# A change to a kernel

A Trainium2 kernel in Tile. Each change is traced through the code before it is run; then its result is given, and at the end why.

## The inputs

From the reference program:

~~~python
D_MODEL = 1024
BATCH = 1
SEQ = 256
DEPTH = 2
N_HEADS = 16
HEAD_DIM = D_MODEL // N_HEADS
D_FF = 4 * D_MODEL
N_A_LAYERS = DEPTH // 2
N_B_LAYERS = DEPTH - N_A_LAYERS
MOBA_BLOCK = 256
MOBA_TOPK = 3
MOBA_Q_CHUNK = 16
FOX_Q_BLOCK = 128
RMS_EPS = 1e-6
NEG_INF = -1e30
DEPTH_2 = 1
EXPAND = 2
D_MIX = EXPAND * D_MODEL
D_SSD = D_MIX // 2
D_MLA = D_MIX - D_SSD
SSD_HEAD_DIM = 64
SSD_HEADS = D_SSD // SSD_HEAD_DIM
SSD_GROUPS = 2
SSD_HPG = SSD_HEADS // SSD_GROUPS
SSD_STATE = 128
CONV_WIDTH = 4
CHUNK = 128
MLA_HEADS = 8
QK_NOPE = 64
QK_ROPE = 32
QK_DIM = QK_NOPE + QK_ROPE
V_HEAD = D_MLA // MLA_HEADS
Q_LORA = 384
KV_LORA = 256
ROPE_THETA = 10000.0
Q_BLOCK = 128
D_FF_2 = 2816
N_MOD = 9
EPS = 1e-6
D_CONV = D_SSD + 2 * SSD_GROUPS * SSD_STATE
IN_WIDTHS = (D_SSD, D_SSD, SSD_GROUPS * SSD_STATE, SSD_GROUPS * SSD_STATE,
             SSD_HEADS, Q_LORA, KV_LORA, QK_ROPE)
D_IN_PROJ = sum(IN_WIDTHS)
IN_SPLITS = tuple(int(v) for v in np.cumsum(IN_WIDTHS)[:-1])
def setup_inputs(seed=0):
    out = dict(first_inputs(seed))
    for name, value in second_inputs(seed + 1).items():
        if name != "x":
            out[name + "_2"] = value
    return out
def setup_inputs(seed=0):
    import zlib
    import numpy as np
    out = dict(_drawn_inputs(seed))
    spreads = {}
    factors = {'attn_norm': 8.0,
     'kv_norm': 8.0,
     'mlp_norm': 3.275,
     'final_norm': 2.708,
     'conv_b_2': 7.442,
     'd_skip_2': 7.442,
     'ssd_norm_w_2': 3.302,
     'q_norm_w_2': 8.0,
     'kv_norm_w_2': 3.142,
     'mla_norm_w_2': 3.257,
     'norm_ffn2_2': 3.438}
    for name, (base, spread) in spreads.items():
        noise = np.random.default_rng([zlib.crc32(name.encode()), seed]).standard_normal(out[name].shape)
        drawn = base * np.exp(spread * noise) if base else spread * noise
        out[name] = __import__('jax').numpy.asarray(drawn.astype(out[name].dtype))
    for name, factor in factors.items():
        out[name] = (out[name] * factor).astype(out[name].dtype)
    return out
~~~

## The kernel

This version passes the check below. Parts that the changes do not touch are left out, as marked.

~~~python
import math
from contextlib import ExitStack
import concourse.bass as bass
import concourse.tile as tile
from concourse import mybir
from concourse._compat import with_exitstack
from concourse.bass_isa import ReduceOp
F32 = mybir.dt.float32
F32R = mybir.dt.float32r
I32 = mybir.dt.int32
AF = mybir.ActivationFunctionType
OP = mybir.AluOpType
AX = mybir.AxisListType
S = 256
D = 1024
H = 16
NEG = -1e30
EPS = 1e-6
TP = 128
F2 = 2816
D_CONV = 1536
INV_FREQ = [10000.0 ** (-i / 16.0) for i in range(16)]
@with_exitstack
def kernel_body(ctx: ExitStack, tc: tile.TileContext, a: dict, out: bass.AP):
    nc = tc.nc
    PE, ACT, DVE, POOL = nc.tensor, nc.scalar, nc.vector, nc.gpsimd
    def pool(name, bufs, **kw):
        return ctx.enter_context(tc.tile_pool(name=name, bufs=bufs, **kw))
    WB, RB = 5, 5
    const = pool("const", 1)
    rawp = pool("rawp", RB)
    whp = pool("whp", WB)
    res = pool("res", 1)
    b4 = pool("b4", 5)
    s2 = pool("s2", 3)
    adap = pool("adap", 2)
    tiny = pool("tiny", 18)
    trp = pool("trp", 4)
    cbp = pool("cbp", 3)
    dram = pool("dram", 1, space=bass.MemoryType.DRAM)
    psa = pool("psa", 4, space=bass.MemoryType.PSUM)
    psm = pool("psm", 4, space=bass.MemoryType.PSUM)
    ctx.enter_context(tc.manual_schedule())
    def acc_ps(shape=(TP, 512)):
        return psa.tile(list(shape), F32, tag="acc", name="acc")
    def mm_ps(shape=(TP, 512)):
        return psm.tile(list(shape), F32, tag="mm", name="mm")
    BUFS = {"x": 4, "q": 12, "m": 10, "ra": 3, "rb": 6, "pr": 3, "pT": 4, "gm": 3, "rr": 1}
    def sb(tag, shape=(TP, 512), dt=F32, name=None):
        return s2.tile(list(shape), dt, tag=tag, name=name or tag, bufs=BUFS[tag])
    def big(shape=(TP, D), name="b", dt=F32):
        return b4.tile(list(shape), dt, tag="b", name=name)
    def tt(shape, name="t", dt=F32):
        return tiny.tile(list(shape), dt, tag="t", name=name)
    def f(ap):
        return ap.bitcast(F32)
    def tok(t):
        return slice(t * TP, (t + 1) * TP)
    def cols(s):
        return slice(s * 512, (s + 1) * 512)
    sides = []
    def start(gen):
        s = [gen, 1]
        sides.append(s)
        return s
    def advance(s):
        try:
            s[1] = next(s[0]) or 1
        except StopIteration:
            sides.remove(s)
    def tick():
        for s in list(sides):
            s[1] -= 1
            if s[1] <= 0:
                advance(s)
    def finish(*some):
        while any(s in sides for s in some):
            for s in some:
                if s in sides:
                    advance(s)
    def after_all(*some):
        while any(s in sides for s in some):
            yield 1
    plan = []
    ready = {}
    at = {"dma": 0, "prep": 0, "live": 0}
# ... lines 87 to 104 left out
    def load_ahead(most=RB):
        while at["dma"] < min(len(plan), at["prep"] + most):
            e = plan[at["dma"]]
            if e[0] is None:
                j, half, kk = e[1:]
                raw = rawp.tile([TP, 2, 512], F32, tag="raw", name="raw")
                src = a["w_ada_2"][0, kk * 256:(kk + 1) * 256, j * D + half * 512:j * D + half * 512 + 512]
            else:
                w, r, m, c0, n = e[:5]
                raw = rawp.tile([TP, m, n], F32, tag="raw", name="raw")
# ... lines 115 to 123 left out
    def prepare():
        i = at["prep"]
        raw, e = ready.pop(i), plan[i]
# ... lines 127 to 131 left out
        if e[6]:
            ready[i] = []
            for k in range(m):
                hi, lo = pair("q", (TP, n))
                ACT.copy(hi, raw[:, k])
                DVE.tensor_tensor(lo, raw[:, k], f(hi), op=OP.subtract)
                ready[i].append((hi, lo))
# ... lines 139 to 141 left out
        else:
            hi = whp.tile([TP, m, n], F32R, tag="wh", name="wh")
            lo = whp.tile([TP, m, n], F32R, tag="wl", name="wl")
        if gain is None:
            ACT.copy(hi, raw)
            (POOL if i in on_pool else DVE).tensor_tensor(lo, raw, f(hi), op=OP.subtract)
        else:
# ... lines 149 to 169 left out
    def done(i):
        ready.pop(i)
        if not (plan[i][6] or plan[i][7]):
            at["live"] -= 1
    def by_t(xT, t):
        return [(x[0][:, j, tok(t)], x[1][:, j, tok(t)]) for x in xT for j in range(4)]
    def part(p, xs, ws, first, last):
        for n, ((xh, xl), (wh, wl)) in enumerate(zip(xs, ws)):
            PE.matmul(p, lhsT=xh, rhs=wh, start=first and n == 0, stop=False)
            PE.matmul(p, lhsT=xh, rhs=wl, start=False, stop=False)
            PE.matmul(p, lhsT=xl, rhs=wh, start=False, stop=last and n == len(ws) - 1)
    def by_token(idx, xs, ps, first=True, last=True, token_first=False, after=None, before=None):
        at_k = [sum(plan[i][2] for i in idx[:n]) for n in range(len(idx))]
        order = [(n, t) for t in range(2) for n in range(len(idx))] if token_first else \
            [(n, t) for n in range(len(idx)) for t in range(2)]
        for n, t in order:
# ... lines 186 to 190 left out
            if t == 1:
                done(idx[n])
            if after is not None and n == len(idx) - 1:
                after(t)
            tick()
    def by_feature(idx, xT, ps, before=None):
# ... lines 197 to 213 left out
    def pair(tag, shape=(TP, 512)):
        return sb(tag, shape, F32R, tag + "h"), sb(tag, shape, F32R, tag + "l")
    def split(hi, lo, src):
        ACT.copy(hi, src)
        DVE.tensor_tensor(lo, src, f(hi), op=OP.subtract)
    def transposed_into(hi, lo, blocks):
        p = mm_ps((TP, len(blocks), TP))
        for j, b in enumerate(blocks):
            PE.transpose(p[:, j, :], b, ident)
        split(hi, lo, p)
    def blocks(x, n=4):
        return [x[:, k * TP:(k + 1) * TP] for k in range(n)]
    def transposed(bl, tag):
        hi, lo = pair(tag, (TP, len(bl), TP))
        transposed_into(hi, lo, bl)
        return [(hi[:, j, :], lo[:, j, :]) for j in range(len(bl))]
    def new_xT():
        return [pair("x", (TP, 4, S)) for _ in range(2)]
    def into_xT(xT, t, s, bl):
        if not xT:
            xT += new_xT()
        hi, lo = xT[s]
        transposed_into(hi[:, :, tok(t)], lo[:, :, tok(t)], bl)
    def hidden_part(q):
        hi, lo = pair("m", (TP, 2, S))
        split(hi, lo, q)
        return [(hi[:, j, :], lo[:, j, :]) for j in range(2)]
    def by_block(hT):
        return lambda t: [(x[:, tok(t)], y[:, tok(t)]) for x, y in hT]
    def square_sum(ss, i, x, n):
        junk = sb("ra", name="junk")
        ACT.activation(out=junk[:, 0:x.shape[1]], in_=x, func=AF.Square, scale=n ** -0.5, accum_out=ss[:, i:i + 1])
    def mean_square(parts, n, eps=EPS):
        ss = tt((TP, 2), "ss")
        for i, x in enumerate(parts):
            square_sum(ss, i, x, n)
        return total(ss, len(parts), eps)
    def total(ss, n, eps):
        v = tt((TP, 1), "v")
        if n == 2:
            POOL.tensor_scalar(v, ss[:, 0:1], ss[:, 1:2], eps, op0=OP.add, op1=OP.add)
        else:
            POOL.tensor_scalar(v, ss[:, 0:1], eps, None, op0=OP.add)
        return v
    def rsqrt(v):
        y = tt((TP, 1), "y")
        POOL.tensor_tensor(y, v, minus_half, op=OP.pow)
        return y
    def warm(func):
        ACT.activation(out=tt((TP, 1), "warm"), in_=minus_half, func=func)
    def halves(x):
        return [x[:, 0:512], x[:, 512:1024]]
    def row_bc(src, n, dst, queue=None):
        (queue or nc.gpsimd).dma_start(dst, src.unsqueeze(0).to_broadcast([TP, n]))
        return dst
# ... lines 269 to 282 left out
    ident = const.tile([TP, TP], F32)
    POOL.memset(ident, 0.0)
    POOL.affine_select(out=ident, in_=ident, pattern=[[-1, TP]], compare_op=OP.not_equal,
                       fill=1.0, base=0, channel_multiplier=1)
    minus_half = const.tile([TP, 1], F32)
    POOL.memset(minus_half, -0.5)
    h = [res.tile([TP, D], F32, name=f"h{t}") for t in range(2)]
    def columns(n, parts, queue):
        rows = sb("ra", (TP, TP), name="rows")
        r = 0
        for src in parts:
            m = src.shape[0]
            queue.dma_start(rows[r:r + m, :], src)
            r += m
        c = const.tile([TP, n], F32, name=f"cols{n}")
        p = mm_ps((TP, n))
        PE.transpose(p, rows[0:n, :], ident[0:n, 0:n])
        DVE.tensor_copy(c, p)
        return c
    def col_list(c, i, n):
        return [c[:, i + k:i + k + 1] for k in range(n)]
    def keep_warm(n):
        p = mm_ps((TP, TP))
        for _ in range(n):
            PE.transpose(p, ident, ident)
# ... lines 308 to 311 left out
    cols1 = const.tile([TP, 24], F32)
    cols2 = const.tile([TP, 89], F32)
    g_mlp = [col_list(cols1, 0, 8), col_list(cols1, 8, 8)]
    g_kv = col_list(cols1, 16, 8)
    def plan_attention(qkv, w_o):
        ids = {}
        for g in range(2):
            for n in ((2, 0, 1) if g == 0 else (0, 1, 2)):
                w, c0, gain = qkv[n]
                ids["qkv"[n], g] = slab(w, 0, 8, c0 + g * 512, 512, gain)
        for g in range(2):
            for s in range(2):
                ids["o", g, s] = slab(w_o, g * 512, 4, s * 512, 512)
        return ids
    def first_slabs(w, c0, n):
        return slab(w, 0, 6, c0, n, m=2, early=3)
    def plan_hidden(ups, w_down, cuts, rate, after=0, ahead=None, following=None):
        up, down = [], []
        for j in range(len(cuts) + 1):
# ... lines 331 to 344 left out
    MLP_CUTS = [(j * 512, 512) for j in range(8)]
    FFN_CUTS = [(0, 512), (2560, 256)] + [(j * 512, 512) for j in range(1, 5)]
# ... lines 347 to 356 left out
    X = {"dt": first["X"] + slab(w_in, 6 * TP, 2, 2560, 400), "ckv": slab(w_in, 0, 8, 2960, 288, m=2),
# ... lines 358 to 379 left out
    ones = const.tile([TP, TP], F32)
    POOL.memset(ones, 1.0)
    upper = const.tile([TP, TP], F32)
    POOL.affine_select(out=upper, in_=ones, pattern=[[1, TP]], compare_op=OP.is_ge,
                       fill=0.0, base=0, channel_multiplier=-1)
    after = const.tile([TP, TP], F32)
    POOL.affine_select(out=after, in_=ones, pattern=[[-1, TP]], compare_op=OP.is_gt,
                       fill=0.0, base=0, channel_multiplier=1)
    dist = const.tile([TP, S], F32)
    POOL.iota(dist, pattern=[[-1, S]], base=TP, channel_multiplier=1, allow_small_or_imprecise_dtypes=True)
    POOL.affine_select(out=dist, in_=dist, pattern=[[-1, S]], compare_op=OP.is_ge, fill=1e32,
                       base=TP, channel_multiplier=1)
    mask = const.tile([TP, S], F32)
    POOL.memset(mask, 0.0)
    POOL.affine_select(out=mask, in_=mask, pattern=[[-1, S]], compare_op=OP.is_ge, fill=NEG,
                       base=TP, channel_multiplier=1)
    ada = {}
    def ada_begin(n):
        acc = adap.tile([TP, 512], F32, tag="ada", name="ada")
        for q in range(2):
            i = 2 * n + q
            ACT.mul(acc[:, q * 256:(q + 1) * 256], b_ada, ident[:, i:i + 1])
        return acc
    def ada_step(raw, j, half, kk):
        n = 2 * j + half
        if kk == 0:
            if half == 0:
                ada[j] = dram.tile([1, D], F32, name=f"mod{j}")
# ... lines 408 to 422 left out
    def modulation(j):
        m = big(name="mod")
        nc.sync.dma_start(m, ada[j].to_broadcast([TP, D]))
        def gain():
            for s in range(2):
                g = row_bc(norm2[j // 3][cols(s)], 512, sb("rb", name="gn"), nc.sync)
                yield 6
                DVE.scalar_tensor_tensor(out=m[:, cols(s)], in0=m[:, cols(s)], scalar=1.0, in1=g,
                                         op0=OP.add, op1=OP.mult)
        if j % 3 == 1:
            start(gain())
        return m
    BY_HALF = (0, 0), (1, 0), (0, 1), (1, 1)
    PACE = [(3, 1, 3, 3, 8), (2, 1, 2, 4, 1), (3, 2, 3, 6, 2)]
    def attention(halves_, scores, biased, values, put, ready_v=lambda: True, pace=None, give=None):
        sc, pT = {}, {}
        spacing, waits = pace[0], pace[1:]
# ... lines 440 to 443 left out
            pr = sb("pr", (TP, nh, (t + 1) * TP))
# ... lines 445 to 460 left out
            o = sb("pT", (TP, nh * (t + 1), TP))
# ... lines 462 to 472 left out
        def weigh(i, o_T, rs):
            t, nh = halves_[i][:2]
            vs = values(i)
            o = mm_ps((TP, nh, vs[0][0].shape[1]))
            for j in range(nh):
                for kb in range(t + 1):
                    PE.matmul(o[:, j, :], lhsT=o_T[:, j * (t + 1) + kb, :], rhs=vs[j][kb], start=kb == 0, stop=kb == t)
            put(i, o, rs)
# ... lines 481 to 499 left out
    HALVES = [(0, 4, 0, 0), (0, 4, 0, 1), (1, 2, 0, 0), (1, 2, 0, 1), (1, 2, 4, 0), (1, 2, 4, 1)]
    def heads_attention(g, q, k, v, bias, mixT):
        mix = [None, None]
        def head(i, j):
            return HALVES[i][2] + HALVES[i][3] + 2 * j
        def scores(i):
# ... lines 506 to 517 left out
            return {i: got[0], i + 1: got[1]}
        def biased(i, pr, sc):
            t, nh = HALVES[i][:2]
            if bias is None:
# ... lines 522 to 528 left out
            for j in range(nh):
                hd = 8 * g + head(i, j)
                DVE.scalar_tensor_tensor(out=pr[:, j, :], in0=sc[:, j, :], scalar=bias["query"][:, t, hd:hd + 1], in1=mk,
                                         op0=OP.add, op1=OP.add)
        def give(i, pT):
            t, nh, h0, _ = HALVES[i]
            o = mm_ps((TP, nh, TP))
# ... lines 536 to 547 left out
        def run():
            yield 3
            yield from attention(HALVES, scores, biased, None, None, lambda: len(v) == 2, PACE[g], give)
# ... lines 551 to 553 left out
        def before(t, k):
            finish(chains[t][k // 4])
# ... lines 556 to 563 left out
                y = sb("ra", (TP, TP), name="rstdb")
# ... lines 565 to 570 left out
            r = sb("rr", (TP, S), name="rrow")
# ... lines 572 to 578 left out
            def before0(t, k):
                if g == 0:
                    before(t, k)
                    if t == 1 and second:
                        second.pop()()
                    if t == 1 and k == 4:
                        rt.append(start(roots(ps, v)))
                        if layer == 1:
                            start_bias()
            by_token(ids["v", g], lambda t: by_t(xT, t), ps, before=before0,
                     after=lambda t: g and evacuate(t, ps, v))
        def evacuate(t, ps, v):
            o = sb("q", name="vtok")
            ACT.mul(o, ps[t], rstd[t])
            v.append(o)
        def queries(n, g, before=()):
            ps = [acc_ps((TP, 2, S)) for _ in range(2)]
            by_feature(ids[n, g], xT, ps)
            finish(*before)
            got = []
            for p in ps:
                o = sb("q", (TP, 2, S), name=n + "T")
                DVE.scalar_tensor_tensor(out=o, in0=p, scalar=0.125 if n == "q" else 1.0,
                                         in1=rrow[0].unsqueeze(1).to_broadcast([TP, 2, S]), op0=OP.mult, op1=OP.mult)
                got.append(o)
            return got
# ... lines 605 to 609 left out
        def start_bias():
            fb.append(start(forget_bias(xT, rstd, bias)))
# ... lines 612 to 623 left out
        def last_mix(t):
            while len(mixT[1][t]) < 4:
                advance(chain1)
            return mixT[1][t]
        def update(t, s):
            DVE.tensor_tensor(h[t][:, cols(s)], acc[t][s], h[t][:, cols(s)], op=OP.add)
            next_chain(t, s)
        token_first([ids["o", 1, s] for s in range(2)], last_mix, acc, False, update, BY_HALF)
    def one_tile(ids, xs, acc, s):
        def products(t):
            n = 0
            for i in ids:
                ws = take(i)
                part(acc[t][s], xs(t)[n:n + len(ws)], ws, False, False)
                n += len(ws)
                if t == 1:
                    done(i)
                tick()
        products(0)
        return lambda: products(1)
# ... lines 644 to 685 left out
        def square(t, s):
            yield 2
            square_sum(ss[t], s, h[t][:, cols(s)], D)
            if s == 1:
                vs[t].append(total(ss[t], 2, EPS))
        def go(t, s):
            chains[t][s] = start(chain(t, s))
        return chains, go
    def residual_chain(first=False):
        xT, vs = [], [[], []]
        chains, go = raw_chain(xT, [None, None], vs, first)
        return xT, vs, chains, go
# ... lines 698 to 724 left out
            def before(k):
                if j == 0:
                    finish(chains[0][k // 4], chains[1][k // 4])
# ... lines 728 to 734 left out
                r = sb("ra", (TP, 2, S), name="relu")
                ACT.activation(out=r, in_=p, func=AF.Relu)
                q = sb("rb", (TP, 2, S), name="sq")
# ... lines 738 to 740 left out
        def update(t, s, p):
            DVE.scalar_tensor_tensor(out=h[t][:, cols(s)], in0=p, scalar=r2[t], in1=h[t][:, cols(s)],
                                     op0=OP.mult, op1=OP.add)
            next_chain(t, s)
        hidden(plans, MLP_CUTS, up, update, order)
    def forget_bias(xT, rstd, bias):
# ... lines 747 to 753 left out
        fT = sb("ra", (H, S), name="fT")
# ... lines 755 to 770 left out
        lfn = sb("ra", (TP, 2, TP), name="lfn")
# ... lines 772 to 776 left out
        pT = mm_ps((TP, S))
        for t in range(2):
            PE.matmul(p[:, t, :], lhsT=upper, rhs=lf[:, t, :], start=True, stop=t == 0)
            PE.matmul(pT[:, tok(t)], lhsT=lfn[:, t, :], rhs=upper, start=True, stop=t == 0)
            if t == 1:
                PE.matmul(p[:, t, :], lhsT=ones, rhs=lf[:, 0, :], start=False, stop=True)
                PE.matmul(pT[:, tok(t)], lhsT=lfn[:, 0, :], rhs=ones, start=False, stop=True)
        bias["query"] = c = const.tile([TP, 2, H], F32, name="c")
        ACT.copy(c, p)
        bias["key"] = k = const.tile([TP, S], F32R, name="ck")
        ACT.copy(k, pT)
        for i in (32, 96):
            DVE.tensor_tensor(k[i:i + 32], pT[i:i + 32], f(k[i:i + 32]), op=OP.subtract)
    const_tiles = {n: const.tile([TP, H], F32, name=n) for n in ("bf_bc", "dtb_bc", "a_bc", "ds_bc")}
    bf_bc, dtb_bc, a_bc, ds_bc = const_tiles.values()
    c_act = const.tile([TP, 8], F32)
    b_ada = const.tile([TP, 256], F32)
    sin = const.tile([TP, 2, 16], F32)
    cos = const.tile([TP, 2, 16], F32)
    wf = [const.tile([TP, 8, H], F32R, name=n) for n in ("wfh", "wfl")]
    def fill_columns(c, parts):
        rows = sb("rb", (TP, TP), name="rows")
        r = 0
        for src in parts:
            m = src.shape[0]
            nc.gpsimd.dma_start(rows[r:r + m, :], src)
            r += m
        yield 12
        p = mm_ps((TP, r))
        PE.transpose(p, rows[0:r, :], ident[0:r, 0:r])
        DVE.tensor_copy(c, p)
    head_of = []
    def heads_of():
        e = tt((TP, H), "e")
        POOL.tensor_tensor(e, ident[:, 0:H], ident[:, 32:32 + H], op=OP.add)
        for i in (64, 96):
            POOL.tensor_tensor(e, e, ident[:, i:i + H], op=OP.add)
        for g in range(2):
            x = big((TP, 8, TP), "of", F32R)
            POOL.tensor_copy(x, e[:, 8 * g:8 * g + 8].unsqueeze(2).to_broadcast([TP, 8, TP]))
            head_of.append(x)
    def setup():
        yield 8
        yield from fill_columns(cols1, [a["mlp_norm"].rearrange("l (k p) -> (l k) p", p=TP),
                                        a["kv_norm"].rearrange("(k p) -> k p", p=TP)])
        raw = sb("rb", (TP, 8, H), name="wf")
        nc.gpsimd.dma_start(raw, a["w_f"].rearrange("(k p) f -> p k f", p=TP))
        for n, t in (("b_f", bf_bc), ("dt_bias_2", dtb_bc), ("a_log_2", a_bc), ("d_skip_2", ds_bc)):
            row_bc(a[n] if n == "b_f" else a[n][0], H, t)
        POOL.tensor_tensor(raw, raw, cols1[:, 16:24].unsqueeze(2).to_broadcast([TP, 8, H]), op=OP.mult)
        POOL.tensor_copy(wf[0], raw)
        POOL.tensor_tensor(wf[1], raw, f(wf[0]), op=OP.subtract)
    def setup2():
# ... lines 830 to 844 left out
        turns = tt((TP, 2, 16), "turns")
        DVE.tensor_tensor(ang, pos.unsqueeze(2).to_broadcast([TP, 2, 16]),
                          freq.unsqueeze(1).to_broadcast([TP, 2, 16]), op=OP.mult)
        DVE.tensor_scalar(turns, ang, 1.0 / (2 * math.pi), 12582912.0, op0=OP.mult, op1=OP.add)
        DVE.tensor_scalar(turns, turns, 12582912.0, None, op0=OP.subtract)
# ... lines 850 to 860 left out
    def modulated(xT, t, src, ys, r, shift):
        for s in range(2):
            DVE.scalar_tensor_tensor(out=ys[s], in0=src[s], scalar=r, in1=shift[:, cols(s)], op0=OP.mult, op1=OP.add)
        yield 8 if t else 4
        into_xT(xT, t, 0, blocks(ys[0]))
        yield 1
        into_xT(xT, t, 1, blocks(ys[1]))
    def add_gated(acc, t, c, gate):
        y = sb("ra", (TP, c.stop - c.start), name="gated")
        DVE.tensor_tensor(y, acc, gate[:, c], op=OP.mult)
        DVE.tensor_tensor(h[t][:, c], h[t][:, c], y, op=OP.add)
    def norm_chain(shift, gain):
        xT, ss, ys, chains = [], [None, None], [[], []], [None, None]
        def part(t, s):
            if s == 0:
                ss[t] = tt((TP, 2), "ss")
            square_sum(ss[t], s, h[t][:, cols(s)], D)
            y = sb("rb", name="hn")
            DVE.tensor_tensor(y, h[t][:, cols(s)], gain[:, cols(s)], op=OP.mult)
            ys[t].append(y)
            if s == 1:
                yield 1
                r = rsqrt(total(ss[t], 2, EPS))
                yield from modulated(xT, t, ys[t], ys[t], r, shift)
        def go(t, s):
            chains[t] = start(part(t, s))
        return xT, chains, go
    def two_norms_chain(fin, shift, gain):
        xT, ss, su, u, chains = [], [None, None], [None, None], [[], []], [None, None]
        def part(t, s):
            if s == 0:
                ss[t], su[t] = tt((TP, 2), "ss"), tt((TP, 2), "su")
            y = sb("rb", name="u")
            DVE.tensor_tensor(y, h[t][:, cols(s)], fin[:, cols(s)], op=OP.mult)
            square_sum(ss[t], s, h[t][:, cols(s)], D)
# ... lines 896 to 898 left out
            if s == 1:
# ... lines 900 to 903 left out
                DVE.scalar_tensor_tensor(out=w, in0=v, scalar=EPS, in1=w, op0=OP.mult, op1=OP.add)
                rr, r = rsqrt(w), rsqrt(v)
                yield from modulated(xT, t, halves(h[t]), [sb("rb", name="hn") for _ in range(2)], rr, shift)
                start(residual(t, r))
        def residual(t, r):
            yield 1
            for s in range(2):
                DVE.tensor_scalar(h[t][:, cols(s)], u[t][s], r, None, op0=OP.mult)
        def go(t, s):
            chains[t] = start(part(t, s))
        return xT, chains, go
    def ready_tokens(chains):
        def before(t, k):
            finish(chains[t])
            if t == 1:
                hold.clear()
        return before
    def ffn(plans, xT, chains, gate, next_chain, between, tail=None):
        pending = []
        def first_up(ids):
            parts = [pair("m", (TP, 2, S)) for _ in range(2)]
            sg = []
            def gates(t):
                x = sb("ra", name="sg")
                ACT.activation(out=x, in_=ps[t], func=AF.Silu)
                sg.append(x)
            def chain(t, q):
                yield 4
                for i, (hi, lo) in enumerate(parts):
                    transposed_into(hi[:, :, tok(t)], lo[:, :, tok(t)], blocks(q)[2 * i:2 * i + 2])
            def products(t):
                q = sb("rb", name="gu")
                DVE.tensor_tensor(q, sg[t], ps[t], op=OP.mult)
                pending.append(start(chain(t, q)))
            ps = [mm_ps() for _ in range(2)]
            by_token(ids[0], lambda t: by_t(xT, t), ps, token_first=True,
                     before=ready_tokens(chains), after=gates)
            ps = [mm_ps() for _ in range(2)]
            by_token(ids[1], lambda t: by_t(xT, t), ps, token_first=True, after=products)
            return [(hi[:, j, :], lo[:, j, :]) for hi, lo in parts for j in range(2)]
        def up(j, ids):
# ... lines 945 to 951 left out
            for p in ps:
                x = sb("ra", (TP, 2, S), name="sg")
                ACT.activation(out=x, in_=p, func=AF.Silu)
                sg.append(x)
            if j == len(FFN_CUTS) - 1:
                warm(AF.Exp)
            ps = [mm_ps((TP, 2, S)) for _ in range(n // S)]
            by_feature(ids[1], xT, ps)
            finish(*pending)
            hT = []
            for x, p in zip(sg, ps):
                q = sb("rb", (TP, 2, S), name="gu")
                DVE.tensor_tensor(q, x, p, op=OP.mult)
                hT += hidden_part(q)
            return hT
        def update(t, s, p):
            add_gated(p, t, cols(s), gate() if callable(gate) else gate)
            next_chain(t, s)
        hidden(plans, FFN_CUTS, up, update, None, tail)
    def rope(dst, src, t, n):
        c, s = (x[:, t, :].unsqueeze(1).to_broadcast([TP, n, 16]) for x in (cos, sin))
        u1, u2 = src[:, :, 0:16], src[:, :, 16:32]
        m = [trp.tile([TP, n, 16], F32, tag="tr", name="tr") for _ in range(4)]
        for o, u, w in ((m[0], u1, c), (m[1], u2, s), (m[2], u2, c), (m[3], u1, s)):
            DVE.tensor_tensor(o, u, w, op=OP.mult)
        DVE.tensor_tensor(dst[:, :, 0:16], m[0], m[1], op=OP.subtract)
        DVE.tensor_tensor(dst[:, :, 16:32], m[2], m[3], op=OP.add)
    def head_T(x, name):
        p = mm_ps((TP, 4, TP))
        for i in range(4):
            PE.transpose(p[0:96, i, :], x[:, i, :], ident)
        o = sb("q", (TP, 4, TP), name=name)
        ACT.copy(o[0:96], p[0:96])
        return o
    def mixer(xT, chains, gate, next_chain, between):
        kern = [col_list(cols2, w * 12, 12) for w in range(4)]
        kbias = col_list(cols2, 48, 12)
        dtr = keep.tile([TP, 2, H], F32, name="dtr")
        dt = keep.tile([TP, 2, H], F32, name="dt")
        dA = keep.tile([TP, 2, H], F32, name="dA")
        decay = keep.tile([TP, H], F32, name="decay")
        ea = keep.tile([TP, H], F32, name="ea")
        kr = [keep.tile([TP, 32], F32, name=f"kr{t}") for t in range(2)]
        cqT, ckT, rq, rk = [[], []], [[], []], [None, None], [None, None]
        latent = []
        def steps():
            e = tt((TP, 2, H), "dte")
            DVE.scalar_tensor_tensor(out=e, in0=dtr, scalar=-1.0, in1=dtr, op0=OP.mult, op1=OP.min)
            ACT.activation(out=e, in_=e, func=AF.Exp)
            yield 4
            l1 = log1p_of(e, (TP, 2, H))
            DVE.scalar_tensor_tensor(out=dt, in0=dtr, scalar=0.0, in1=l1, op0=OP.max, op1=OP.add)
            DVE.scalar_tensor_tensor(out=dA, in0=dt, scalar=-1.0, in1=a_bc.unsqueeze(1).to_broadcast([TP, 2, H]),
                                     op0=OP.mult, op1=OP.mult)
            yield 8
            p = mm_ps((TP, 2, H))
            PE.matmul(p[:, 0, :], lhsT=after, rhs=dA[:, 0, :], start=True, stop=True)
            PE.matmul(p[:, 1, :], lhsT=upper, rhs=dA[:, 1, :], start=True, stop=True)
            ACT.activation(out=decay, in_=p[:, 0, :], func=AF.Exp)
            ACT.activation(out=ea, in_=p[:, 1, :], func=AF.Exp)
        def latent_chain(x, n, dst, r, t, eps_n):
            ss = tt((TP, 2), "ss")
            square_sum(ss, 0, x[:, 0:eps_n], eps_n)
            yield 4
            v = tt((TP, 1), "v")
            POOL.tensor_scalar(v, ss[:, 0:1], EPS, 96.0 if r is rq else 1.0, op0=OP.add, op1=OP.mult)
            r[t] = rsqrt(v)
            dst[t] += transposed(blocks(x, n), "m")
        def queries(t):
            DVE.tensor_tensor(dtr[:, t, :], ps1[t][:, 0:H], dtb_bc, op=OP.add)
            x = sb("rb", (TP, 384), name="cq")
            ACT.copy(x, ps1[t][:, H:400])
            latent.append(start(latent_chain(x, 3, cqT, rq, t, 384)))
            if t == 1:
                latent.append(start(steps()))
        def keys(t):
            x = sb("rb", (TP, 288), name="ckv")
            ACT.copy(x, ps2[t])
            latent.append(start(latent_chain(x, 2, ckT, rk, t, 256)))
            rope(kr[t].unsqueeze(1), x[:, 256:288].unsqueeze(1), t, 1)
        xs = lambda t: by_t(xT, t)
        ps1 = [acc_ps((TP, 400)) for _ in range(2)]
        by_token(X["dt"], xs, ps1, token_first=True, before=ready_tokens(chains), after=queries)
        ps2 = [acc_ps((TP, 288)) for _ in range(2)]
        by_token(X["ckv"], xs, ps2, after=keys)
        def conv(ps, c0, dsts):
            for i, (p, y) in enumerate(zip(ps, dsts)):
                for c in range(2):
                    cc = c0 + 2 * i + c
                    ACT.activation(out=y[:, c, :], in_=p[:, c, :], func=AF.Identity, scale=kern[3][cc], bias=kbias[cc])
                for c in range(2):
# ... lines 1043 to 1047 left out
                    yield 1
                th = sb("ra", (TP, 2, S), name="th")
                ACT.activation(out=th, in_=y, func=AF.Tanh)
                DVE.scalar_tensor_tensor(out=y, in0=th, scalar=1.0, in1=y, op0=OP.add, op1=OP.mult)
# ... lines 1052 to 1054 left out
        def by_head(x):
            return x.rearrange("p (h d) -> p h d", d=64)
        def inputs(g, ps):
            xf = [sb("rb", (TP, 2, S), name="xf") for _ in range(2)]
            yield from conv(ps, 4 * g, xf)
            yield 3
            for t in range(2):
# ... lines 1062 to 1064 left out
                x, y = sb("m", name="xs"), sb("m", name="xdt")
                ACT.copy(x, p.rearrange("p a b -> p (a b)"))
                for o, w in ((y, dt[:, t, 8 * g:8 * g + 8]), (x, ds_bc[:, 8 * g:8 * g + 8])):
                    POOL.tensor_tensor(by_head(o), by_head(x), w.unsqueeze(2).to_broadcast([TP, 8, 64]), op=OP.mult)
                xs_tok[t][g], xdt[t][g] = x, y
                yield 1
# ... lines 1071 to 1076 left out
        def query_heads(x, t):
            rope(x[:, :, 64:96], x[:, :, 64:96], t, 4)
            yield 5
            qT[t].append(head_T(x, "qT"))
        def key_heads(x, t):
            POOL.tensor_copy(x[:, :, 64:96], kr[t].unsqueeze(1).to_broadcast([TP, 4, 32]))
            yield 1
            kT[t].append(head_T(x, "kT"))
        for hf in range(2):
            ps = [mm_ps((TP, 4, 96)) for _ in range(2)]
            def q_out(t):
                x = sb("rb", (TP, 4, 96), name="qtok")
                ACT.mul(x, ps[t], rq[t])
                heads.append(start(query_heads(x, t)))
            by_token(X["uq", hf], lambda t: cqT[t], [p.rearrange("p a b -> p (a b)") for p in ps], after=q_out)
            ktok = [sb("rb", (TP, 4, 96), name="ktok") for _ in range(2)]
            vt = [sb("q", (TP, 4, TP), name="vt") for _ in range(2)]
            for q in range(2):
                ps = [mm_ps((TP, 2, 192)) for _ in range(2)]
                def kv_out(t):
                    ACT.mul(ktok[t][:, 2 * q:2 * q + 2, 0:64], ps[t][:, :, 0:64], rk[t])
                    ACT.mul(vt[t][:, 2 * q:2 * q + 2, :], ps[t][:, :, 64:192], rk[t])
                    if q == 1:
                        heads.append(start(key_heads(ktok[t], t)))
                        v[t].append(vt[t])
                by_token(X["ukv", hf, q], lambda t: ckT[t], [p.rearrange("p a b -> p (a b)") for p in ps],
                         after=kv_out)
        halves_ = [(0, 4, 0), (0, 4, 4)] + [(1, 2, g) for g in range(0, 8, 2)]
        ym = [big(name="ym") for _ in range(2)]
        ymT, yT = [[], []], [[], []]
        def scores(i):
            t, nh, g = halves_[i]
            p = mm_ps((TP, nh, (t + 1) * TP))
            for j in range(nh):
                hf, hd = divmod(g + j, 4)
                for kb in range(t + 1):
                    PE.matmul(p[:, j, tok(kb)], lhsT=qT[t][hf][0:96, hd, :], rhs=kT[kb][hf][0:96, hd, :],
                              start=True, stop=True)
            return {i: p}
        def biased(i, pr, sc):
            t, nh, g = halves_[i]
            mk = (mask[:, TP:S] if t == 0 else mask).unsqueeze(1).to_broadcast([TP, nh, (t + 1) * TP])
            DVE.tensor_tensor(pr, sc, mk, op=OP.add)
        def values(i):
            t, nh, g = halves_[i]
            return [[v[kb][(g + j) // 4][:, (g + j) % 4, :] for kb in range(t + 1)] for j in range(nh)]
        ss = [tt((TP, 2), "ss") for _ in range(2)]
        norms = []
        def put(i, o, rs):
            t, nh, g = halves_[i]
            DVE.tensor_tensor(ym[t][:, g * TP:(g + nh) * TP].rearrange("p (h d) -> p h d", d=TP), o,
                              rs.unsqueeze(2).to_broadcast([TP, nh, TP]), op=OP.mult)
            if (g + nh) % 4 == 0:
                norms.append(start(latent_norm(t, g // 4)))
# ... lines 1131 to 1137 left out
            yield 2
            for i in range(2):
                ACT.mul(ym[t][:, cols(i)], ym[t][:, cols(i)], r)
            for i in range(2):
                yield 3
                ymT[t] += transposed(blocks(ym[t][:, cols(i)]), "q")
        def latent_attention():
            yield from after_all(*heads)
            yield from attention(halves_, scores, biased, values, put, pace=PACE[2])
        conv_bc = start(conv(ps_bc, 8, [bT, cT]))
        ps = [acc_ps((TP, 2, S)) for _ in range(2)]
        mla = start(latent_attention())
        by_feature(X["xs", 0], xT, ps)
        in0 = start(inputs(0, ps))
        ps = [acc_ps((TP, 2, S)) for _ in range(2)]
        by_feature(X["xs", 1], xT, ps)
        def ssd(g):
            hs = slice(8 * g, 8 * g + 8)
            p = mm_ps((TP, TP))
            PE.transpose(p, bT[:, g, 0:TP], ident)
            bt = cbp.tile([TP, TP], F32, tag="cb", name="bt")
            ACT.copy(bt, p)
            xd = sb("rb", name="xdd")
            POOL.tensor_tensor(by_head(xd), by_head(xdt[0][g]), decay[:, hs].unsqueeze(2).to_broadcast([TP, 8, 64]),
                               op=OP.mult)
            cb = []
            for t in range(2):
                p = mm_ps((TP, TP))
                PE.matmul(p, lhsT=bT[:, g, tok(t)], rhs=cT[:, g, tok(t)], start=True, stop=True)
                x = cbp.tile([TP, TP], F32, tag="cb", name="cb")
                DVE.tensor_tensor(x, p, upper, op=OP.mult)
                cb.append(x)
            units = [(t, b) for t in range(2) for b in range(2)]
            ms = {}
            prev = None
            for s in range(len(units) + 2):
                if s < len(units):
                    t, b = units[s]
                    h0 = 8 * g + 4 * b
                    m = sb("gm", (TP, 4, TP))
                    POOL.tensor_tensor(m, after.unsqueeze(1).to_broadcast([TP, 4, TP]),
                                       dA[:, t, h0:h0 + 4].unsqueeze(2).to_broadcast([TP, 4, TP]), op=OP.mult)
                    ms[s] = m
                if s >= 2:
                    t, b = units[s - 2]
                    m, y = ms.pop(s - 2), xs_tok[t][g]
                    p = mm_ps((TP, 256))
                    for i in range(4):
                        c0 = (4 * b + i) * 64
                        PE.matmul(p[:, i * 64:(i + 1) * 64], lhsT=m[:, i, :], rhs=xdt[t][g][:, c0:c0 + 64],
                                  start=True, stop=True)
                    DVE.tensor_tensor(y[:, b * 256:(b + 1) * 256], y[:, b * 256:(b + 1) * 256], p, op=OP.add)
                if 1 <= s <= len(units):
                    t, b = units[s - 1]
                    m = ms[s - 1]
                    p = mm_ps((TP, 4, TP))
                    for i in range(4):
                        PE.matmul(p[:, i, :], lhsT=m[:, i, :], rhs=upper, start=True, stop=True)
                    ACT.activation(out=m, in_=p, func=AF.Exp)
                    DVE.tensor_tensor(m, m, cb[t].unsqueeze(1).to_broadcast([TP, 4, TP]), op=OP.mult)
                if s == 1:
                    p = mm_ps()
                    PE.matmul(p, lhsT=bt, rhs=xd, start=True, stop=True)
                    prev = sb("rb", name="prev")
                    ACT.copy(prev, p)
                if s == 3:
                    p = mm_ps()
                    PE.matmul(p, lhsT=cT[:, g, tok(1)], rhs=prev, start=True, stop=True)
                    yo = sb("ra", (TP, 8, 64), name="yo")
                    DVE.tensor_tensor(yo, by_head(p), ea[:, hs].unsqueeze(2).to_broadcast([TP, 8, 64]), op=OP.mult)
                    y = xs_tok[1][g]
                    DVE.tensor_tensor(y, y, yo.rearrange("p h d -> p (h d)"), op=OP.add)
                yield 2
        def gated(g, sz):
            for t in range(2):
                y = xs_tok[t][g]
                DVE.scalar_tensor_tensor(out=y, in0=sz[t], scalar=0.5, in1=y, op0=OP.mult, op1=OP.mult)
            ss = [tt((TP, 2), "ss") for _ in range(2)]
            for t in range(2):
                square_sum(ss[t], 0, xs_tok[t][g], 512)
            yield 2
            r = [rsqrt(total(ss[t], 1, EPS)) for t in range(2)]
            yield 3
            for t in range(2):
                y = xs_tok[t][g]
                DVE.tensor_scalar(y, y, r[t], None, op0=OP.mult)
            yield 2
            for t in range(2):
                yT[t] += transposed(blocks(xs_tok[t][g]), "m")
                yield 3
        def state_space(g, sz, *before):
            yield from after_all(*before)
            yield from ssd(g)
            while len(sz) < 2:
                yield 1
            if g == 1:
                warm(AF.Silu)
            yield from gated(g, sz)
# ... lines 1236 to 1239 left out
        for g in range(2):
            psz = [acc_ps() for _ in range(2)]
            def z_out(t):
                finish(mla)
                th = sb("ra", name="th")
                ACT.activation(out=th, in_=psz[t], func=AF.Tanh, scale=0.5)
                y = sb("pT", name="sz")
                DVE.scalar_tensor_tensor(out=y, in0=th, scalar=1.0, in1=psz[t], op0=OP.add, op1=OP.mult)
                sz[g].append(y)
            by_token(X["z", g], xs, psz, after=z_out)
            if g == 0:
                finish(in1)
# ... lines 1252 to 1266 left out
        def update(t, s):
            add_gated(acc[t][s], t, cols(s), gate)
            next_chain(t, s)
        def last_part(t):
            while len(yT[t]) < 8:
                advance(ssd1)
            return yT[t][4:8]
        token_first([X["out", 3, s] for s in range(2)], last_part, acc, False, update, rest=rest)
    for x, picks in ((A0["o", 0, 1], (0, 1)), (A0["o", 1, 1], (0, 1)), (A1["o", 0, 1], (0, 1)),
# ... lines 1276 to 1279 left out
        on_pool.update(x[n] for n in picks)
    keep = const
    squares = []
    xT, vs, chains, go = residual_chain(True)
    for t in range(2):
        for s in range(2):
            go(t, s)
    hold.append(True)
    midway.append(lambda: finish(chains[0][0]))
    second.append(lambda: (hold.clear(), start(setup())))
# ... lines 1290 to 1294 left out
    def ahead0(j):
        if j == 0:
            start(setup2())
        elif j == 5:
            heads_of()
# ... lines 1300 to 1304 left out
    def ahead1(j):
        if j in (3, 4, 5):
            mods[j - 3] = modulation(j - 3)
        elif j == 6:
            warm(AF.Silu)
            fin = row_bc(a["final_norm"], D, big(name="fin"))
            late["ffn1"] = two_norms_chain(fin, mods[0], mods[1])
    mlp(1, M1, cur[0], cur[1], cur[2], lambda t, s: late["ffn1"][2](t, s), ahead1, None)
    def ahead2(j):
        if j in (3, 4, 5):
            mods[j] = modulation(j)
        if j == 5:
            late["mix"] = norm_chain(mods[3], mods[4])
    ffn(F1, late["ffn1"][0], late["ffn1"][1], mods[2], lambda t, s: late["mix"][2](t, s), ahead2)
    def ahead3():
        mods.update((i, modulation(i)) for i in range(6, 8))
        late["ffn2"] = norm_chain(mods[6], mods[7])
    mixer(late["mix"][0], late["mix"][1], mods[5], lambda t, s: late["ffn2"][2](t, s), ahead3)
    def ahead4(j):
        if j == 4:
            mods[8] = modulation(8)
        elif j == 2:
            late["fin"] = row_bc(a["norm_final_2"], D, big(name="fin"))
# ... lines 1328 to 1344 left out
    def go_last(t, s, c=None):
        if (t, s) == (1, 1) and c is None:
            return
        if (t, s) not in z:
            z[t, s] = sb("rb", name="z")
        c0, n = c if c else (0, 512)
        hc = slice(s * 512 + c0, s * 512 + c0 + n)
# ... lines 1352 to 1372 left out
_INS = ['x', 'attn_norm', 'moba_w_qkv', 'fox_w_q', 'w_o', 'kv_norm', 'w_kv', 'w_f', 'b_f', 'mlp_norm',
# ... lines 1374 to 1378 left out
_OUTS = [((1, 256, 1024), 'float32')]
def kernel(**inputs):
# ... lines 1381 to 1387 left out
    for name in _INS:
        a = _np.ascontiguousarray(inputs[name])
        arrays[f"in_{name}_dram"] = a
        args[name] = nc.dram_tensor(f"in_{name}_dram", a.shape, _mybir.dt.from_np(a.dtype), kind="ExternalInput").ap()
    outs = []
    for i, (shape, dtype) in enumerate(_OUTS):
        dt = _mybir.dt.from_np(_np.dtype(dtype))
        outs.append(nc.dram_tensor(f"out_{i}_dram", shape, dt, kind="ExternalOutput").ap())
# ... lines 1396 to 1401 left out
~~~

## The check

Each version is built for the chip and then run in the instruction-level simulator with its race detector on. The run must end, and the outputs must be finite and agree with the reference within bounds. A version can fail by a data race, a semaphore race, a deadlock, NaN or inf, wrong values, a read of memory that it has not written, or a refusal by the build. The simulator fills memory that was never written with NaN and refuses most reads of bytes that still belong to an earlier tile. Tile gives a tile its slot at its first write; tiles of one tag take their slots in the order in which the code first writes them, while other ready work may be reordered; a deadlock over slots is found when the kernel is built.

## Change 1, to the kernel above

~~~diff
--- before.py
+++ after.py
@@ -45,7 +45,7 @@
         return psa.tile(list(shape), F32, tag="acc", name="acc")
     def mm_ps(shape=(TP, 512)):
         return psm.tile(list(shape), F32, tag="mm", name="mm")
-    BUFS = {"x": 4, "q": 12, "m": 10, "ra": 3, "rb": 6, "pr": 3, "pT": 4, "gm": 3, "rr": 1}
+    BUFS = {"x": 4, "q": 12, "m": 10, "ra": 3, "rb": 6, "pr": 3, "pT": 4, "gm": 1, "gx": 2, "rr": 1}
     def sb(tag, shape=(TP, 512), dt=F32, name=None):
         return s2.tile(list(shape), dt, tag=tag, name=name or tag, bufs=BUFS[tag])
     def big(shape=(TP, D), name="b", dt=F32):
@@ -989,6 +989,8 @@
         dtr = keep.tile([TP, 2, H], F32, name="dtr")
         dt = keep.tile([TP, 2, H], F32, name="dt")
         dA = keep.tile([TP, 2, H], F32, name="dA")
+        dAp = [keep.tile([TP, 2, H], F32R, name="dAp") for _ in range(2)]
+        after_r = keep.tile([TP, TP], F32R, name="after_r")
         decay = keep.tile([TP, H], F32, name="decay")
         ea = keep.tile([TP, H], F32, name="ea")
         kr = [keep.tile([TP, 32], F32, name=f"kr{t}") for t in range(2)]
@@ -1003,6 +1005,8 @@
             DVE.scalar_tensor_tensor(out=dt, in0=dtr, scalar=0.0, in1=l1, op0=OP.max, op1=OP.add)
             DVE.scalar_tensor_tensor(out=dA, in0=dt, scalar=-1.0, in1=a_bc.unsqueeze(1).to_broadcast([TP, 2, H]),
                                      op0=OP.mult, op1=OP.mult)
+            split(*dAp, dA)
+            ACT.copy(after_r, after)
             yield 8
             p = mm_ps((TP, 2, H))
             PE.matmul(p[:, 0, :], lhsT=after, rhs=dA[:, 0, :], start=True, stop=True)
@@ -1174,10 +1178,10 @@
                 if s < len(units):
                     t, b = units[s]
                     h0 = 8 * g + 4 * b
-                    m = sb("gm", (TP, 4, TP))
-                    POOL.tensor_tensor(m, after.unsqueeze(1).to_broadcast([TP, 4, TP]),
-                                       dA[:, t, h0:h0 + 4].unsqueeze(2).to_broadcast([TP, 4, TP]), op=OP.mult)
-                    ms[s] = m
+                    ms[s] = [sb("gx", (TP, 4, TP), F32R) for _ in range(2)]
+                    for m, d in zip(ms[s], dAp):
+                        POOL.tensor_tensor(m, upper.unsqueeze(1).to_broadcast([TP, 4, TP]),
+                                           f(d)[:, t, h0:h0 + 4].unsqueeze(2).to_broadcast([TP, 4, TP]), op=OP.mult)
                 if s >= 2:
                     t, b = units[s - 2]
                     m, y = ms.pop(s - 2), xs_tok[t][g]
@@ -1189,10 +1193,10 @@
                     DVE.tensor_tensor(y[:, b * 256:(b + 1) * 256], y[:, b * 256:(b + 1) * 256], p, op=OP.add)
                 if 1 <= s <= len(units):
                     t, b = units[s - 1]
-                    m = ms[s - 1]
                     p = mm_ps((TP, 4, TP))
-                    for i in range(4):
-                        PE.matmul(p[:, i, :], lhsT=m[:, i, :], rhs=upper, start=True, stop=True)
+                    for i, m in enumerate(ms[s - 1]):
+                        PE.matmul(p, lhsT=after_r, rhs=m, start=i == 0, stop=i == 1)
+                    m = ms[s - 1] = sb("gm", (TP, 4, TP))
                     ACT.activation(out=m, in_=p, func=AF.Exp)
                     DVE.tensor_tensor(m, m, cb[t].unsqueeze(1).to_broadcast([TP, 4, TP]), op=OP.mult)
                 if s == 1:
~~~

### Trace

1. The diff, hunk by hunk.
   - `BUFS`: tag "gm" goes from 3 slots to 1, and a new tag "gx" gets 2. Each tile is [128, 4, 128] of 4 bytes, which is 2 KiB per partition.
   - `mixer` tiles: two `dAp` tiles [128, 2, 16] F32R, both from `keep` with `name="dAp"`, and one `after_r` [128, 128] F32R.
   - `steps`: `split(*dAp, dA)` and `ACT.copy(after_r, after)` are added after `dA` is written.
   - `ssd`, first block: POOL now writes two "gx" tiles per unit, `upper` times the two parts of `dA`, in place of one "gm" tile.
   - `ssd`, third block: two 512-column matmuls with `lhsT=after_r` replace four 128-column ones, and a "gm" tile is taken for the exponential.

2. Space. "gm" plus "gx" is 1 + 2 = 3 tiles, or 6 KiB, as 3 "gm" tiles were before. Growth is at most 128 + 128 + 512 = 768 bytes per partition, before any padding. The total cannot be formed from the printed lines, and the growth is small.

3. Algebra of the decay exponent. Before, `p[:, i, :]` was the sum over k of `after[k,a]*dA[k]*upper[k,l]`, with `dA` carried by the stationary operand. Now `after_r` is stationary and `m` holds `upper[k,l]*dA[k]`, so the sum has the same terms. The hi and lo products add into the same `p` with `start=i == 0, stop=i == 1`. A 0/1 factor leaves each part unchanged, so hi plus lo carries `dA` as the other F32R pairs in this kernel do. The values agree.

4. Legality. `p` is 4 × 128 = 512 fp32, one 2 KiB bank, and the Trainium skill's PSUM page caps a matmul output at one bank. `start=True` on the first matmul clears the whole bank's bits, and no other group is open in that tile. Both matmul operands are F32R. POOL reads and writes only SBUF here: `upper`, `f(d)` and the "gx" tile. Writing an F32R tile from F32 inputs on POOL also appears in `POOL.tensor_tensor(wf[1], raw, f(wf[0]), op=OP.subtract)`. Nothing is refused on these operands.

5. Python names. In `for m, d in zip(ms[s], dAp)` the variable `m` is reused, but each later block fetches its own. At s=1, `ms[0]` changes from a list to the "gm" tile. At s=2, `ms.pop(0)` yields that tile, whose `m[:, i, :]` is then legal. At s=5, `ms.pop(3)` yields the tile set at s=4. The indices hold.

6. "gm" with one slot. At s=1 unit 0 takes the slot. At s=2 the matmuls `lhsT=m[:, i, :]` of unit 0 come first in the code, and only then does unit 1 write "gm". At s=5 only the read of unit 3 is left. One slot is enough; the cost is that `ACT.activation(out=m...)` waits for the PE.

7. "gx" with two slots. At s=0 unit 0 fills both. At s=1 the code puts POOL's writes for unit 1 ahead of PE's reads of unit 0. Does that close a cycle? The reads of unit 0 need `after_r`, unit 0's "gx" tiles and an "mm" slot, none of which comes from POOL's blocked instruction. PE has its own queue and can go on, then release both slots. At s=3 unit 3 waits on unit 2 in the same way, and at s=4 nothing is written. No cycle follows from the engine order. What `manual_schedule` adds is not shown, so some risk remains here.

8. `after_r` is written by `ACT.copy` in `steps`, before `yield 8`, and its readers are the `ssd` matmuls. The tile dependency orders the two. One writer, one tile, one name: closed.

9. The `dAp` slots. `dAp = [keep.tile([TP, 2, H], F32R, name="dAp") for _ in range(2)]`, and before the mixer `keep = const`, where `const = pool("const", 1)`. So the pool has one slot per tag, and no tag is passed. Tiles of one tag share the pool's slots, and an untagged tile takes its tag from its name. Do the two tiles then get separate memory? The printed code treats a name as the key to a slot: `kr` uses `name=f"kr{t}"`, `wf` uses `"wfh"` and `"wfl"`, `const_tiles` uses `name=n`, and `h` uses `name=f"h{t}"`. In each of these, tiles in a one-slot pool live together under different names. If the tag were the variable on the left of the assignment, the two `kr` tiles or the two `wf` tiles would share one slot while both are live, which the passing code rules out. The `dAp` tiles share both the variable and the name, so under either keying they share one slot.

10. Tracing `split(*dAp, dA)` with that one slot. `ACT.copy(hi, src)` is the first write of `dAp[0]`, and it takes the slot. `DVE.tensor_tensor(lo, src, f(hi), op=OP.subtract)` is the first write of `dAp[1]`, so it needs the slot. The slot is released only after every accessor of `dAp[0]`, and this same subtraction reads `f(hi)`. It therefore waits for a release that waits for itself.

11. Could some reordering release the slot sooner? `dAp[0]` is also read by POOL in `ssd` for both groups, by `f(d)[:, t, h0:h0 + 4]` in the units s = 0 to 3. Those reads come later still and are paired with reads of `dAp[1]`. No ordering of ready work frees the slot before the subtraction, because the subtraction is itself one of its accessors. The wait has no exit.

12. Ranking. Step 10 gives a wait on itself that holds on every schedule and that the build meets while assigning slots. Step 7 is only a stall as far as the printed lines show. Values, operands and space raise no objection. The forecast is a deadlock over the `dAp` slot, found when the kernel is built; the remaining doubt is whether an untagged tile really takes its tag from its name.

Verdict before the run: it deadlocks (chance of passing: 8 in 100).

### Result

The version deadlocked.

~~~text
DeadlockException: Deadlock detected!
Tile dAp_8822 (needed by I-9019, InstTensorTensor from kernel.py::218) is waiting for a slot of tag 'dAp' (without tag= or offset=, a tile's tag is its name) of pool 'const' (bufs=1); all of that tag's slots are held by dAp_8821.
Tile raw_9043 (needed by I-9044, InstDMACopy from kernel.py::118) is waiting for a slot of tag 'raw' (without tag= or offset=, a tile's tag is its name) of pool 'rawp' (bufs=5); all of that tag's slots are held by raw_8902, raw_8908, raw_8955, raw_8973, raw_9025.
If the tiles on a line above must be live at the same time, raise bufs= for their tag or give some of them another tag.
  line 1400, in kernel: with _tile.TileContext(nc) as tc:
~~~

## Trying a fix

Steps 9 and 10 found this fault: dAp_8822, needed by I-9019 at line 218, waits for the only slot of tag 'dAp' in pool 'const' (bufs=1), held by dAp_8821. The raw_9043 line, with all five 'raw' slots held, is likely a stall behind it.

~~~diff
--- before.py
+++ after.py
@@ -990,5 +990,5 @@
         dt = keep.tile([TP, 2, H], F32, name="dt")
         dA = keep.tile([TP, 2, H], F32, name="dA")
-        dAp = [keep.tile([TP, 2, H], F32R, name="dAp") for _ in range(2)]
+        dAp = [keep.tile([TP, 2, H], F32R, name=n) for n in ("dAph", "dApl")]
         after_r = keep.tile([TP, TP], F32R, name="after_r")
         decay = keep.tile([TP, H], F32, name="decay")
~~~

Two names give two tags, so both parts live together and the subtraction no longer waits for its own operand's slot. The second slot costs 128 bytes per partition before padding, and the unseen SBUF total is a small risk. The two "gx" slots and one "gm" slot might hide a second deadlock, but each release depends on PE reads that need nothing from the waiting POOL write. The algebra holds, so passing is likely. Chance of passing: 88 in 100.

The patched version passed the check.

The run confirms that two names end the wait and, as the whole version was checked, that the two "gx" slots and one "gm" slot close no cycle; the patched version was not run on a chip. The patch cures the fault and orders nothing extra. It gives up no part of the change and costs one more 128-byte slot per partition before padding. The printed lines show no other place to mend.

## Why change 1 failed

The deciding rule is the message's own: without `tag=` or `offset=`, a tile's tag is its name, so two tiles of one name in a pool with one slot share that slot. A slot cannot pass on at an instruction that still reads its holder. Before the change `dA` was a single tile with no split parts, and paired tiles in the same pool, such as `"wfh"` and `"wfl"`, differ in name.

On a chip. The build stops while the instructions are being ordered, so no program exists and nothing reaches a chip.

The trace in hindsight. The verdict was right. Steps 9 and 10 decided it and hold. Recounted: each `dAp` tile is 2 × 16 × 4 = 128 bytes and `after_r` is 512, so step 2's 768 holds. The message settles step 12's doubt: the tag is the name. Step 7's doubt over the two "gx" slots under `manual_schedule` is settled for the check too: the patched version leaves that block where it was and passes.

To carry over. When a change creates several tiles of one name without `tag=` or `offset=`, count how many of them must be live at the same time and compare that with the `bufs` for their tag. An instruction that first writes one of them and reads another needs both live. If there are too few slots, give the tiles their own names or tags, or raise `bufs`.
